# A change to a kernel

A Trainium2 kernel in raw Bass. Each change is traced through the code before it is run; then its result is given, and at the end why.

## The inputs

From the reference program:

~~~python
D_MODEL = 1024
BATCH = 1
SEQ = 512
DEPTH = 2
HEAD_DIM = 64
N_HEADS = D_MODEL // HEAD_DIM
N_MIXERS = 4
GROUP_HEADS = N_HEADS // N_MIXERS
GROUP_WIDTH = GROUP_HEADS * HEAD_DIM
D_FF = 4 * D_MODEL
NORM_EPS = 1e-6
Q_BLOCK = 128
NEG_INF = -1e30
FORCE = 1e30
TINY = 1e-30
N_BUCKETS = 32
MAX_DISTANCE = 128
N_BIAS_HEADS = 3 * GROUP_HEADS
MOBA_BLOCK = 256
MOBA_TOPK = 3
MOBA_Q_CHUNK = 64
NSA_KV_DIM = HEAD_DIM
CMP_LEN = 32
CMP_STRIDE = 16
CMP_HIDDEN = 256
SLC_LEN = 64
SLC_TOPN = 4
WINDOW = 512
DIFF_HALF = HEAD_DIM // 2
SPLIT_SIZES = ((GROUP_WIDTH,) * 3
               + (GROUP_WIDTH,) * 3
               + (GROUP_WIDTH,)
               + (NSA_KV_DIM,) * 6
               + (3 * GROUP_HEADS,)
               + (GROUP_WIDTH,) * 3)
D_IN = sum(SPLIT_SIZES)
D_FF_2 = 2816
D_POOL = 256
POOL_WINDOWS = (2, 4, 8, 16)
POOL_GROUP = D_POOL // len(POOL_WINDOWS)
D_CONV = 256
CONV_WIDTH = 3
NA_HEADS = 8
NA_HEAD_DIM = 64
D_NA = NA_HEADS * NA_HEAD_DIM
def setup_inputs(seed=0):
    out = dict(first_inputs(seed))
    for name, value in second_inputs(seed + 1).items():
        if name != "x":
            out[name + "_2"] = value
    return out
def setup_inputs(seed=0):
    import zlib
    import numpy as np
    out = dict(_drawn_inputs(seed))
    spreads = {}
    factors = {'cmp_pos_k': 23.094,
     'cmp_pos_v': 3.044,
     'diff_lambda': 15.2,
     'pool_scale_2': 3.249,
     'rpb_2': 64.0}
    for name, (base, spread) in spreads.items():
        noise = np.random.default_rng([zlib.crc32(name.encode()), seed]).standard_normal(out[name].shape)
        drawn = base * np.exp(spread * noise) if base else spread * noise
        out[name] = jnp.asarray(drawn.astype(out[name].dtype))
    for name, factor in factors.items():
        out[name] = (out[name] * factor).astype(out[name].dtype)
    return out
~~~

## The kernel

This version passes the check below. Parts that the changes do not touch are left out, as marked.

~~~python
import math
from collections import namedtuple
from contextlib import ExitStack
import numpy as np
import concourse.bass as bass
from concourse import mybir
ALU = mybir.AluOpType
ACT = mybir.ActivationFunctionType
AX = mybir.AxisListType
F32 = mybir.dt.float32
F32R = mybir.dt.float32r
P = 128
DEPTH = 2
SEQ = 512
D_MODEL = 1024
NT = SEQ // P
NC = D_MODEL // P
HEAD = 64
# ... lines 19 to 21 left out
D_FF = 4 * D_MODEL
# ... lines 23 to 31 left out
SLC_LEN, SLC_TOPN = 64, 4
N_SLC = SEQ // SLC_LEN
DIFF_HALF = HEAD // 2
# ... lines 35 to 51 left out
PART = 8
PARTS1 = D_FF // P // PART
PARTS2 = (8, 8, 6)
assert sum(PARTS2) * P == D_FF2
SLOTS = 4
BLOCKS_AT = 12 * SEQ
PIECE = NC * P
R_ATT, R_OUT = 8, NC // SLOTS
R_UP, R_DOWN = PART // SLOTS, NC // SLOTS
ROUND_OUT = R_ATT
ROUND_MLP = ROUND_OUT + R_OUT
R_PART1 = R_UP + R_DOWN
ROUNDS1 = ROUND_MLP + PARTS1 * R_PART1
# ... lines 65 to 72 left out
GP_SETUP = NC // 2
GP_MLP = 12 + NC
GP_PART1 = (PART + NC) // 2
GPS1 = GP_MLP + PARTS1 * GP_PART1
GP_FFN = sum(PARTS2) + len(PARTS2) * NC // 2
GP_NA = GP_FFN
# ... lines 79 to 82 left out
SPLITS1, SPLITS2 = 1, 4
# ... lines 84 to 101 left out
A_ORDER = ("c s w g p0 p1 C0 C1 v0 C2 C3 q0 C4 C5 k0 C6 C7 v1 "
           "q1 k1 v2 q2 k2 v3 q3 k3 v4 q4 k4 v5 q5 k5").split()
A_AT = {name: n for n, name in enumerate(A_ORDER)}
# ... lines 105 to 155 left out
    at, out = 0, {}
# ... lines 157 to 165 left out
def emit(nc, x_in, weights, const_in, bucket_in, par1_in, par2_in, table_in, rpb_in, out):
    with ExitStack() as ctx:
        def sb(name, shape, dtype=F32):
            return ctx.enter_context(nc.sbuf_tensor(name, shape, dtype))
        def sem(name):
            return ctx.enter_context(nc.semaphore(name))
        bias_rows = nc.dram_tensor("bias_rows", (12, SEQ + P), F32, kind="Internal").ap()
        bias_scratch = nc.dram_tensor("bias_scratch", (12, P, SEQ + P), F32, kind="Internal").ap()
        xT = sb("xT", [P, NC, SEQ])
        with ExitStack() as mixed_ctx:
            scaledH = mixed_ctx.enter_context(nc.sbuf_tensor("scaledH", [P, NC, SEQ], F32R))
        mixT = sb("mixT", [P, NC, SEQ])
        opH = sb("opH", [P, NC, SEQ], F32R)
        opL = sb("opL", [P, NC, SEQ], F32R)
        wraw = sb("wraw", [P, SLOTS, PIECE])
        wH = sb("wH", [P, SLOTS, PIECE], F32R)
        wL = sb("wL", [P, SLOTS, PIECE], F32R)
# ... lines 183 to 196 left out
        rows = sb("rows", [P, 2, SEQ])
# ... lines 198 to 207 left out
        def p1(name):
            return par1[:, PAR1[name][0]:PAR1[name][1]]
        def p2(name):
            return par2[:, PAR2[name][0]:PAR2[name][1]]
        ident, ones = c("ident"), c("ones")
# ... lines 213 to 220 left out
        side = cut(8 * SEQ).rearrange("p (i s) -> p i s", i=8)
# ... lines 222 to 272 left out
        squares = space[:, 16:16 + NC, :]
# ... lines 274 to 276 left out
        stat = rows[:, 1, :]
        square_sum, variance = space[:, 30, :], space[:, 31, :]
        last_square = space[:, 30, :]
# ... lines 280 to 302 left out
        def bank(name):
            return ctx.enter_context(nc.psum_tensor(name, [P, SEQ], F32))
        acc = [bank("acc0"), bank("acc1")]
        scp = [bank("score0"), bank("score1")]
        trp = [bank("trans0"), bank("trans1")]
        outp, spare = bank("outp"), bank("spare")
        w_loaded = [sem(f"w_loaded{s}") for s in range(SLOTS)]
        pieces_done, half_streamed = sem("pieces_done"), sem("half_streamed")
        evacuated = [sem("evacuated0"), sem("evacuated1")]
        const_rest = sem("const_rest")
        const_loaded, table_loaded = sem("const_loaded"), sem("table_loaded")
        x_loaded = [sem(f"x_loaded{t}") for t in range(NT)]
# ... lines 315 to 320 stand in the diff
        squares_added, ln_total, mean_squared, var_ready = (
            sem("squares_added"), sem("ln_total"), sem("mean_squared"), sem("var_ready"))
# ... lines 323 to 325 left out
        pe_end, act_end, dve_end, pool_end = sem("pe_end"), sem("act_end"), sem("dve_end"), sem("pool_end")
        x_turned, vec_ready, vec_copied, tab_set = (sem("x_turned"), sem("vec_ready"), sem("vec_copied"),
                                                            sem("tab_set"))
        scaled_hi, scaled_lo, out_done = sem("scaled_hi"), sem("scaled_lo"), sem("out_done")
        squared, summed, rstd_ready = sem("squared"), sem("summed"), sem("rstd_ready")
        chunk_squared, square_added = sem("chunk_squared"), sem("square_added")
        stat_ready, ln_stat_ready = sem("stat_ready"), sem("ln_stat_ready")
# ... lines 333 to 352 left out
        gate_exp, gate_folded = sem("gate_exp"), sem("gate_folded")
# ... lines 354 to 361 left out
        def settle(eng, *waits):
            waits = [(s, eng.compute_val(value)) for s, value in waits]
            eng.wait_ge(const_loaded, 16)
            for s, value in waits:
                eng.wait_ge(s, value)
        def begin(eng, stage):
            settle(eng, *[(end, stage) for end in (pe_end, act_end, dve_end, pool_end)])
        def finish(eng, end):
            eng.drain().then_inc(end, 1)
# ... lines 371 to 373 left out
        def x_bank(t, half):
            return (acc, trp)[t % 2][half]
        def x_part(a, t, half):
            return a[:, half * SLOTS:(half + 1) * SLOTS, t * P:(t + 1) * P]
        def by_key(bank, n):
            return bank[:, 0:n * P].rearrange("p (j s) -> p j s", s=P)
        def by_chunk(bank):
            return bank[:, :].rearrange("p (k s) -> p k s", k=SLOTS)
        @block.sync
        def _(sp):
            first = CONST["neg_rows"][1]
            sp.dma_start(const[:, 0:first], const_in[:, 0:first]).then_inc(const_loaded, 16)
            def piece(offset, width, slot, split):
                if split is not None:
                    sp.wait_ge(split_done, split)
# ... lines 389 to 437 left out
        def _(pe):
            def product(slot, rnd, accum, n=NC, hi=opH, lo=opL, ready=None):
                pe.wait_ge(split_done, rnd * SLOTS + slot + 1)
# ... lines 441 to 447 left out
                mm.then_inc(pieces_done, 1)
            def group(j, rnd, gp, n=NC, hi=opH, lo=opL, ready=None):
                pe.wait_ge(evacuated[j % 2], gp + j // 2)
                product(j, rnd, acc[j % 2], n, hi, lo, ready)
            def four(rnd, gp, n=NC, hi=opH, lo=opL, ready=None):
                for j in range(SLOTS):
                    group(j, rnd, gp, n, hi, lo, ready if j == 0 else None)
            def down(rounds, gps, hids, n):
# ... lines 456 to 462 stand in the diff
                for k in range(NC):
                    pe.wait_ge(op_hi, n * NC + (k + 1))
# ... lines 465 to 478 stand in the diff
                pe.wait_ge(split_done, rnd * SLOTS + (slot + 1))
                for k in range(n):
                    w = slice(k * P, (k + 1) * P)
                    pe.matmul(accum, wH[:, slot, w], hi[:, k, :], start=k == 0, stop=False)
                    pe.matmul(accum, wH[:, slot, w], lo[:, k, :], start=False, stop=False)
                    pe.matmul(accum, wL[:, slot, w], hi[:, k, :], start=False, stop=False)
                    if d == 2 and k == n - 4:
                        pe.wait_ge(evacuated[0], gp + 1)
                        pe.matmul(scp[0][:, :], ones, xT[:, 0, :], start=True, stop=True).then_inc(centre_summed, 1)
# ... lines 488 to 491 left out
                pe.matmul(accum, share[:, :], centre[:, :], start=False, stop=True).then_inc(pieces_done, 1)
            def keep_warm(rnd, count):
                pe.wait_ge(split_done, rnd * SLOTS + 1)
                for _ in range(count):
                    pe.matmul(spare[:, :], wH[:, 0, 0:P], wH[:, 0, 0:SEQ], start=True, stop=True)
            def norm(n, last, rnd):
                settle(pe, (stat_ready, n))
                pe.matmul(scp[0][:, :], ones, stat, start=True, stop=False)
                keep_warm(rnd, 3)
                pe.wait_ge(last_squared, last)
                pe.matmul(scp[0][:, :], ones, last_square, start=False, stop=True).then_inc(summed, 1)
                keep_warm(rnd, 13)
                finish(pe, pe_end)
            def layer_norm(m, rnd, gp):
# ... lines 506 to 508 left out
                pe.matmul(scp[0][:, :], ones, xT[:, NC - 1, :], start=False, stop=True).then_inc(ln_summed, 1)
                settle(pe, (ln_total, m + 1))
                pe.matmul(scp[1][:, :], ones, square_sum, start=True, stop=True).then_inc(ln_var, 1)
# ... lines 512 to 526 left out
            def attention(layer):
                at = layer * MAPS1
                done, gp = layer * (ROUNDS1 * SLOTS), layer * GPS1 + GP_SETUP
                def open_piece(name):
                    m = A_BANK[name]
                    pe.wait_ge(evacuated[m % 2], gp + m // 2)
                    pe.wait_ge(split_done, done + (A_AT[name] + 1))
                    return A_AT[name] % SLOTS, acc[m % 2][:, :]
                def piece(name, cuts=(2, 5, NC - 1)):
# ... lines 536 to 541 stand in the diff
                        elif name == STREAM[-1] and n == OUT_A - 1:
                            mm.then_inc(half_streamed, 1)
# ... lines 544 to 548 left out
                def landed(name):
                    m = A_BANK[name]
                    pe.wait_ge(evacuated[m % 2], gp + (m // 2 + 1))
# ... lines 552 to 559 left out
                def compress(n):
                    slot = A_AT[f"C{n}"] % SLOTS
                    pe.wait_ge(split_done, done + (A_AT[f"C{n}"] + 1))
                    for k in range(per):
                        l = n * per + k
                        w = slice(k * CMP_HIDDEN, (k + 1) * CMP_HIDDEN)
                        to = scp[0][:, 0:CMP_HIDDEN]
# ... lines 567 to 574 stand in the diff
                for i, to in ((1, trp[0]), (2, trp[1])):
                    for t in range(NT):
                        mm = pe.transpose(to[:, t * P:(t + 1) * P], side[:, i, t * P:(t + 1) * P], ident)
# ... lines 578 to 743 left out
            def na_piece(layer, n):
# ... lines 745 to 747 left out
                for k in range(NC):
# ... lines 749 to 752 left out
                    if k == NC - 1:
                        mm.then_inc(pieces_done, 1)
# ... lines 755 to 761 left out
            def neighbourhood(layer):
# ... lines 763 to 765 left out
                gp = layer * GPS2 + (GP_B2 + GP_NA)
                def scores(u):
# ... lines 768 to 770 left out
                    if t == 0:
                        for name in (f"q{pair}", f"k{pair}"):
                            pe.wait_ge(evacuated[NA_AT[name] % 2], gp + (NA_AT[name] // 2 + 1))
# ... lines 774 to 842 left out
            def turn_x(t):
                pe.wait_ge(x_loaded[t], 16)
                for k in range(NC):
                    half = k // SLOTS
                    if t >= 2 and k % SLOTS == 0:
                        pe.wait_ge(evacuated[half], t - 1)
                    at = t * D_MODEL + k * P
# ... lines 850 to 861 stand in the diff
            pe.wait_ge(tab_set, 1)
            pe.matmul(spare[0:12, 0:SEQ], tab33[:, :], bucket[:, 0:SEQ], start=True, stop=True)
# ... lines 864 to 878 stand in the diff
                attention(layer)
                rounds, gps = layer * ROUNDS1 + ROUND_MLP, layer * GPS1 + (GP_SETUP + GP_MLP)
                group(0, rounds, gps, NC, scaledH, scaledL, lambda k: (scaled_lo, layer * NC + (k + 1)))
                settle(pe, (stat_ready, layer * 2 + 1))
                pe.matmul(scp[0][:, :], ones, stat, start=True, stop=True).then_inc(summed, 1)
                for j in range(1, SLOTS):
                    group(j, rounds, gps, NC, scaledH, scaledL)
                with pe.Fori(1, R_UP) as r:
                    four(r + rounds, r * 2 + gps, NC, scaledH, scaledL)
                down(rounds + R_UP, gps + PART // 2, layer * (PARTS1 * PART), PART)
                with pe.Fori(1, PARTS1) as part:
                    rounds = layer * ROUNDS1 + part * R_PART1 + ROUND_MLP
                    gps = layer * GPS1 + part * GP_PART1 + (GP_SETUP + GP_MLP)
# ... lines 892 to 898 stand in the diff
                hids = layer * (2 * sum(PARTS2)) + DEPTH * PARTS1 * PART
                ffn(layer * SPLITS2 + (SPLIT_B2 - 1), rounds, gps, hids, layer * 3)
                layer_norm(layer * 3, rounds + ROUND_NA, gps + (GP_FFN - NC // 2))
                neighbourhood(layer)
                first_groups(layer * SPLITS2 + (SPLIT_B2 + 1), rounds + ROUND_OUT2, gps + GP_OUT2, acc)
# ... lines 904 to 918 left out
        def _(act):
            def copy(to, src, scale=1.0):
                return act.activation(to, src, ACT.Copy, scale=scale)
            def power(rs, src, scale, eps, n_ready):
                act.activation(rs, src, ACT.Ln, scale=scale, bias=eps)
                act.drain()
                act.activation(rs, rs, ACT.Exp, scale=-0.5).then_inc(n_ready, 1)
# ... lines 926 to 931 stand in the diff
                power(rows[:, 0, :], scp[0][:, :], 1.0 / D_MODEL, eps_norm, rstd_ready)
# ... lines 933 to 935 left out
            def centred_squares(m, gp, rounds):
                def next_high(d):
                    rnd, slot = rounds + d // SLOTS, d % SLOTS
                    act.wait_ge(w_loaded[slot], rnd * 16 + 32)
                    act.wait_ge(pieces_done, rnd * SLOTS + (slot + 1))
                    copy(wH[:, slot, :], wraw[:, slot, :]).then_inc(next_rounded, 1)
# ... lines 942 to 944 left out
                copy(centre[:, :], scp[0][:, :], -1.0 / P).then_inc(centre_ready, 1)
                next_high(2)
                for k in range(NC):
# ... lines 948 to 953 left out
                    act.activation(chunk_squares[:, k % 2, :], xT[:, k, :], ACT.Square).then_inc(ln_squared, 1)
            def layer_norm(m, at, which):
                act.wait_ge(ln_summed, m + 1)
                act.activation(variance, scp[0][:, :], ACT.Square, scale=1.0 / D_MODEL).then_inc(mean_squared, 1)
# ... lines 958 to 960 left out
                if m == 3 * DEPTH - 1:
                    for k in range(NC):
                        act.wait_ge(ln_scaled, m * NC + k + 1)
                        act.activation(xT[:, k, :], xT[:, k, :], ACT.Identity, bias=biases[k]).then_inc(out_ready, 1)
                    return
                for k in range(NC):
                    act.wait_ge(ln_scaled, m * NC + k + 1)
                    act.activation(opH[:, k, :], xT[:, k, :], ACT.Identity, bias=biases[k]).then_inc(op_hi, 1)
                for k in range(NC):
                    act.wait_ge(op_lo, at * NC + k + 1)
# ... lines 971 to 979 left out
            def attention(layer):
                at = layer * MAPS1
                done = layer * (ROUNDS1 * SLOTS)
                def high_for(n):
# ... lines 984 to 986 left out
                    copy(wH[:, slot, :], wraw[:, slot, :]).then_inc(high_done, 1)
                def out_of(name):
                    m = A_BANK[name]
                    act.wait_ge(pieces_done, done + (A_AT[name] + 1))
                    scale = 1.0
                    if name[0] == "v":
                        to = vT
                    elif name[0] in "qk":
                        core = int(name[1])
                        to = cores[core]["qk".index(name[0])]
                        if name[0] == "q":
                            scale = (DIFF_HALF if core in (2, 3) else HEAD) ** -0.5
                    elif name[0] == "p":
                        to, scale = side[:, 4 + int(name[1]), :], HEAD ** -0.5
                    else:
                        to = side[:, "cswg".index(name), :]
                    src = trp[m % 2] if name in "wg" else acc[m % 2]
                    copy(to, src[:, :], scale).then_inc(evacuated[m % 2], 1)
                    if name[0] == "v":
                        act.drain().then_inc(v_ready, 1)
                def values_by_key(core):
# ... lines 1008 to 1014 stand in the diff
                load_t5(t5_nsa, HEADS, HEADS, t5_loaded)
                load_stage_bias(0)
                for i, to, src in ((1, vs_nat, trp[0]), (2, vw_nat, trp[1])):
                    act.wait_ge(ns_turned, layer * 3 + i)
                    copy(flat2(to), src[:, :])
                    copy(side[HEAD:P, i, :], side[0:HEAD, i, :]).then_inc(ns_keys, 1)
                act.wait_ge(ns_turned, layer * 3 + 3)
                act.activation(gates, outp[:, :].rearrange("p (t g) -> p t g", t=NT)[:, :, 0:12], ACT.Exp,
                               scale=-1.0).then_inc(gate_exp, 1)
# ... lines 1024 to 1030 left out
                act.wait_ge(pieces_done, done + (A_AT["C7"] + 1))
                copy(rows[:, 1, 0:CMP_HIDDEN], scp[0][:, 0:CMP_HIDDEN]).then_inc(hid_out, 1)
# ... lines 1033 to 1040 left out
                act.activation(gt[:, :, 0:N_CMP], gx[:, :, 0:N_CMP], ACT.Square).then_inc(hid_sq, 1)
                act.wait_ge(hid_poly, layer + 1)
                act.activation(gt[:, :, 0:N_CMP], gt[:, :, 0:N_CMP], ACT.Exp,
                               scale=-2.0 * math.sqrt(2.0 / math.pi)).then_inc(hid_exp, 1)
# ... lines 1045 to 1064 left out
                copy(pcT, trp[1][:, :]).then_inc(pc_copied, 1)
                act.wait_ge(imp_ready, layer + 1)
                act.wait_ge(pc_turned, layer * 2 + 2)
                copy(pcT, trp[0][:, :]).then_inc(pc_copied, 1)
# ... lines 1069 to 1166 left out
            def neighbourhood(layer):
                mb = layer * (2 * NA_UNITS) + DEPTH * MAPS1
                tb = layer * (2 * NA_UNITS) + DEPTH * TRS1
                def out_of(n):
                    name = NA_ORDER[n]
                    act.wait_ge(pieces_done, layer * (ROUNDS2 * SLOTS) + ((ROUND_B2 + ROUND_NA) * SLOTS + n + 1))
                    q, kk, _ = na_qkv(int(name[1]))
                    src, done = (outp if n == 2 else acc[n % 2])[:, :], evacuated[n % 2]
                    by_row = src.rearrange("p (r c) -> p r c", r=GRID_H)
                    if name[0] == "q":
                        copy(q.rearrange("p (t r c) -> p r t c", r=GRID_H, t=NT),
                             src.rearrange("p (r t c) -> p r t c", r=GRID_H, t=NT), HEAD ** -0.5).then_inc(done, 1)
                    elif name[0] == "k":
                        copy(kk.rearrange("p (c r) -> p r c", r=GRID_H), by_row).then_inc(done, 1)
                    elif name[0] == "v":
                        copy(vT.rearrange("p (c r) -> p r c", r=GRID_H), by_row).then_inc(done, 1)
                        act.drain().then_inc(v_ready, 1)
                    else:
                        copy(side[:, int(name[1]), :], src).then_inc(done, 1)
# ... lines 1186 to 1198 left out
                def turned_out(u):
# ... lines 1200 to 1202 left out
                    for hh in range(2):
                        act.wait_ge(transposed, tb + (2 * u + hh + 1))
                        copy(turned_tile(hh, u % NT, first, n), by_key(trp[hh], n)).then_inc(pt_ready, 1)
# ... lines 1206 to 1222 left out
            def ffn(stage, rounds, count, m, at, which):
                def gate(r, j, src):
                    settle(act, (pieces_done, r * SLOTS + rounds * SLOTS + 2 * j + 1),
                           *[(evacuated[1], r * 2 + count)][j:])
                    act.activation(evac[:, j, :], src[:, :], ACT.Silu).then_inc(evacuated[0], 1)
                    act.drain().then_inc(silu_ready, 1)
                act.preload_act_table(ACT.Silu)
                for part, (r_gu, n) in enumerate(zip(R_GU, PARTS2)):
# ... lines 1231 to 1233 left out
                    with act.Fori(1 if part == 0 else 0, r_gu) as r:
                        for j in range(2):
                            gate(r, j, acc[0])
                    rounds, count = rounds + r_gu + R_DOWN, count + n + NC // 2
                act.preload_act_table_set("natural_log_exp_and_others")
                centred_squares(m, count - NC // 2, rounds - R_DOWN)
                layer_norm(m, at, which)
# ... lines 1241 to 1246 stand in the diff
            load_par1(0)
            act.wait_ge(const_loaded, 16)
            copy(share[:, :], ones, 1.0 / P)
# ... lines 1250 to 1257 stand in the diff
                    act.wait_ge(vec_ready, 1)
                    copy(vec[:, 0:SEQ], spare[0:12, 0:SEQ])
                    copy(vec[:, SEQ:SEQ + P], outp[0:12, 0:P])
# ... lines 1261 to 1266 stand in the diff
                begin(act, stage + ST_ATT)
                norm(layer * 2)
                norm_high(layer, mixT)
# ... lines 1270 to 1272 left out
                norm(layer * 2 + 1)
                with act.Fori(0, PARTS1) as part:
                    gps = layer * GPS1 + part * GP_PART1 + (GP_SETUP + GP_MLP)
# ... lines 1276 to 1283 stand in the diff
            norm_high(DEPTH, xT)
            finish(act, act_end)
            for layer in range(DEPTH):
                stage = layer * STAGES2 + ST_B2
                begin(act, stage + ST_FFN1)
                act.dma_start(par2[:, :], par2_in[bass.ds(layer, 1), :, 0:PAR2_W].rearrange("o p n -> p (o n)")
                              ).then_inc(par_loaded, 16)
# ... lines 1291 to 1309 left out
        def _(dve):
            def split(rnd, slot):
                dve.wait_ge(w_loaded[slot], rnd * 16 + 32)
                dve.wait_ge(pieces_done, rnd * SLOTS + slot + 1)
                split_piece(slot)
# ... lines 1315 to 1317 left out
            def low_part(slot):
                dve.drain()
                dve.tensor_tensor(wL[:, slot, :], wraw[:, slot, :], wH[:, slot, :].bitcast(F32), ALU.subtract
                                  ).then_inc(split_done, 1)
# ... lines 1322 to 1335 stand in the diff
                    dve.tensor_tensor(wL[:, d % SLOTS, :], wraw[:, d % SLOTS, :], wH[:, d % SLOTS, :].bitcast(F32),
                                      ALU.subtract).then_inc(split_done, 1)
# ... lines 1338 to 1360 left out
            def layer_norm(m, which, at):
# ... lines 1362 to 1365 left out
                def scale(k):
# ... lines 1367 to 1388 left out
                for k in range(NC):
                    settle(dve, (op_hi, at * NC + k + 1))
                    dve.scalar_tensor_tensor(opL[:, k, :], xT[:, k, :], biases[k], opH[:, k, :].bitcast(F32),
                                             ALU.add, ALU.subtract).then_inc(op_lo, 1)
# ... lines 1393 to 1397 left out
            def attention(layer):
                at = layer * MAPS1
                gp = layer * GPS1 + GP_SETUP
                def split_for(n):
                    slot = n % SLOTS
                    dve.wait_ge(high_done, layer * ((R_ATT + R_OUT) * SLOTS) + (n + 1))
                    dve.tensor_tensor(wL[:, slot, :], wraw[:, slot, :], wH[:, slot, :].bitcast(F32), ALU.subtract
                                      ).then_inc(split_done, 1)
# ... lines 1406 to 1669 left out
            def neighbourhood(layer):
                mb = layer * (2 * NA_UNITS) + DEPTH * MAPS1
                tb = layer * (2 * NA_UNITS) + DEPTH * TRS1
                gp = layer * GPS2 + (GP_B2 + GP_NA)
# ... lines 1674 to 1745 left out
            def add_tile(rounds, r, j, scale):
                dve.wait_ge(pieces_done, r * SLOTS + rounds * SLOTS + j + 1)
                tile = r * SLOTS + j
                x = xT[:, tile, :] if isinstance(tile, int) else xT[:, bass.ds(tile, 1), :].rearrange("p a s -> p (a s)")
                if scale is None:
                    ins = dve.tensor_tensor(x, acc[j % 2][:, :], x, ALU.add)
                else:
                    ins = dve.scalar_tensor_tensor(x, x, scale, acc[j % 2][:, :], ALU.mult, ALU.add)
                ins.then_inc(evacuated[j % 2], 1)
            def add_out(rounds, scale=None):
                with dve.Fori(0, R_OUT) as r:
                    for j in range(SLOTS):
                        add_tile(rounds, r, j, scale)
                        split(r + rounds, j)
# ... lines 1760 to 1766 left out
            def ffn(stage, rounds, silu, m, which, at, par_at=None):
                def hidden(r, j, src):
                    split(r + rounds, 2 * j)
                    dve.wait_ge(silu_ready, silu + r * 2 + j + 1)
                    dve.wait_ge(pieces_done, r * SLOTS + rounds * SLOTS + 2 * j + 2)
                    dve.scalar_tensor_tensor(raw[:, j, :], src[:, :], 0.5, evac[:, j, :], ALU.mult,
                                             ALU.mult).then_inc(evacuated[1], 1)
# ... lines 1774 to 1779 left out
                for part, (r_gu, n) in enumerate(zip(R_GU, PARTS2)):
# ... lines 1781 to 1788 left out
                    else:
                        add_centred(rounds + r_gu, m, None)
                        if par_at is not None:
                            dve.wait_ge(par_loaded, par_at)
# ... lines 1793 to 1804 left out
            for t in range(NT):
                if t < SLOTS - 1:
                    dve.wait_ge(w_loaded[t], 16)
# ... lines 1808 to 1816 stand in the diff
                gate = slice(A_AT["g"], A_AT["g"] + 1)
                gate_high, gate_low = (w[:, gate, :].rearrange("p s (k n) -> p (s k) n", k=NC) for w in (wH, wL))
                dve.drain()
# ... lines 1820 to 1829 stand in the diff
                        waits = [(pieces_done, rounds * SLOTS + (j + 1)), (rstd_ready, layer * 2 + 2)]
                        if j >= 2:
                            waits.append((relu_ready, tiles + (j - 1)))
                        settle(dve, *waits)
                        dve.scalar_tensor_tensor(evac[:, j % 2, :], acc[j % 2][:, :], 0.0, rows[:, 0, :],
                                                 ALU.max, ALU.mult).then_inc(evacuated[j % 2], 1)
                        dve.drain()
                        dve.tensor_tensor(raw[:, j % 2, :], evac[:, j % 2, :], evac[:, j % 2, :], ALU.mult)
# ... lines 1838 to 1848 stand in the diff
                ffn(stage + ST_FFN1, layer * ROUNDS2 + ROUND_B2, layer * (2 * sum(PARTS2)),
                    layer * 3, 0, layer * SPLITS2 + SPLIT_B2, layer * 16 + 16 * (DEPTH + 2))
# ... lines 1851 to 1857 left out
                split(out_rounds + 1, SLOTS - 1)
                finish(dve, dve_end)
                ffn(stage + ST_FFN2, layer * ROUNDS2 + (ROUND_B2 + ROUND_FFN2),
                    layer * (2 * sum(PARTS2)) + sum(PARTS2), layer * 3 + 2, 2, layer * SPLITS2 + (SPLIT_B2 + 3))
# ... lines 1862 to 1868 stand in the diff
                    pool.tensor_tensor(to, xT[:, k, :], xT[:, k, :], ALU.mult)
                    pool.drain()
                    if k > 0:
                        pool.tensor_tensor(stat, stat, to, ALU.add)
                pool.drain().then_inc(stat_ready, 1)
# ... lines 1874 to 1883 left out
            def window_means(i):
# ... lines 1885 to 1894 left out
                for w in POOL_WINDOWS[0:2 * i + 2]:
# ... lines 1896 to 1902 left out
                    if w in POOL_WINDOWS[2 * i:2 * i + 2]:
                        g = slice(HEAD * done, HEAD * (done + 1))
                        pool.tensor_tensor(pcT[g], pads[at][g, border:border + SEQ],
                                           c("inv_count")[g, i * SEQ:(i + 1) * SEQ], ALU.mult)
                        pool.drain()
# ... lines 1908 to 1913 stand in the diff
                begin(pool, stage + ST_ATT)
                pool.memset(cmp_bias[:, :, :, :], NEG)
# ... lines 1916 to 1923 left out
                for u, x in enumerate(UNITS):
# ... lines 1925 to 1928 left out
                    for hh in range(2):
# ... lines 1930 to 1934 left out
                        settle(pool, *waits)
                        pool.tensor_tensor(
# ... lines 1937 to 1939 left out
                            ALU.add).then_inc(sel_ready, 1)
                gps = layer * GPS1 + GP_SETUP
                for k in range(1, NC):
                    settle(pool, (chunk_squared, layer * NC + (k + 1)))
                    pool.tensor_tensor(stat, stat, chunk_squares[:, k % 2, :], ALU.add).then_inc(square_added, 1)
                    pool.drain()
                pool.drain().then_inc(stat_ready, 1)
# ... lines 1947 to 1951 left out
            for layer in range(DEPTH):
# ... lines 1953 to 1958 left out
                gp = layer * GPS2 + (GP_B2 + GP_NA)
# ... lines 1960 to 1983 left out
def _constants():
# ... lines 1985 to 1998 left out
    own = (np.arange(NT)[None, :, None] * P + p[:, :, None]) // SLC_LEN
# ... lines 2000 to 2025 left out
    at = np.concatenate([[0], np.cumsum(sizes)]).tolist()
# ... lines 2027 to 2053 left out
        for part in range(PARTS1):
# ... lines 2055 to 2105 left out
        at = (RPB_PAD - 1 + (np.arange(NA_HEADS) * RPB_H * RPB_W)[None, :, None, None]
              + ((GRID_H - 1 - row)[:, None, None, None] + np.arange(GRID_H)[None, None, :, None]) * RPB_W
              - col[:, None, None, None] + np.arange(NA_REACH)[None, None, None, :])
# ... lines 2109 to 2137 left out
~~~

## The check

Each version is built for the chip and then run in the instruction-level simulator with its race detector on. The run must end, and the outputs must be finite and agree with the reference within bounds. A version can fail by a data race, a semaphore race, a deadlock, NaN or inf, wrong values, a read of memory that it has not written, or a refusal by the build. The simulator fills memory that was never written with NaN and refuses most reads of bytes that still belong to an earlier tile.

## Change 1, to the kernel above

~~~diff
--- before.py
+++ after.py
@@ -315,6 +315,9 @@
         par_loaded, rpb_loaded = sem("par_loaded"), sem("rpb_loaded")
         split_done, high_done = sem("split_done"), sem("high_done")
         op_raw, op_hi, op_lo = sem("op_raw"), sem("op_hi"), sem("op_lo")
+        plain_hi, plain_lo = sem("plain_hi"), sem("plain_lo")
+        plain_hi_read, plain_lo_read = sem("plain_hi_read"), sem("plain_lo_read")
+        x_stat_ready = sem("x_stat_ready")
         last_squared, next_rounded = sem("last_squared"), sem("next_rounded")
         centre_summed, centre_ready, centre_out, first_centred = (
             sem("centre_summed"), sem("centre_ready"), sem("centre_out"), sem("first_centred"))
@@ -456,7 +459,7 @@
                 for r in range(R_DOWN):
                     four(r + rounds, r * 2 + gps, n, hidH, hidL,
                          (lambda k: (hid_ready, hids + k + 1)) if r == 0 else None)
-            def first_groups(n, rnd, gp, banks, folded=None):
+            def first_groups(n, rnd, gp, banks):
                 for j in range(2):
                     pe.wait_ge(evacuated[j], gp)
                 pe.wait_ge(split_done, rnd * SLOTS + len(banks))
@@ -465,14 +468,44 @@
                     w = slice(k * P, (k + 1) * P)
                     for j, bank in enumerate(banks):
                         pe.matmul(bank[:, :], wH[:, j, w], opH[:, k, :], start=k == 0, stop=False)
-                        if j != folded:
-                            pe.matmul(bank[:, :], wL[:, j, w], opH[:, k, :], start=False, stop=False)
+                        pe.matmul(bank[:, :], wL[:, j, w], opH[:, k, :], start=False, stop=False)
                 for j, bank in enumerate(banks):
                     for k in range(NC):
                         pe.wait_ge(op_lo, n * NC + (k + 1))
                         mm = pe.matmul(bank[:, :], wH[:, j, k * P:(k + 1) * P], opL[:, k, :],
                                        start=False, stop=k == NC - 1)
                     mm.then_inc(pieces_done, 1)
+            def plain_groups(layer, gp):
+                rnd, banks, gate = layer * ROUNDS1, acc + trp, A_AT["g"]
+                if layer == 0:
+                    for j in range(2):
+                        pe.wait_ge(evacuated[j], gp)
+                for k in range(NC):
+                    pe.wait_ge(plain_hi, layer * NC + (k + 1))
+                    w = slice(k * P, (k + 1) * P)
+                    for j in (2, 0, 1):
+                        if k == 0:
+                            pe.wait_ge(split_done, rnd * SLOTS + (j + 1))
+                            if j < 2:
+                                pe.wait_ge(evacuated[j], gp)
+                        pe.matmul(banks[j][:, :], wH[:, j, w], opH[:, k, :], start=k == 0, stop=False)
+                        pe.matmul(banks[j][:, :], wL[:, j, w], opH[:, k, :], start=False, stop=False)
+                    if k == SLOTS:
+                        pe.wait_ge(*((x_stat_ready, 1) if layer == 0 else (stat_ready, 2 * layer)))
+                        pe.matmul(scp[0][:, :], ones, stat, start=True, stop=True).then_inc(summed, 1)
+                pe.wait_ge(gate_folded, layer + 1)
+                for k in range(NC):
+                    pe.matmul(banks[gate][:, :], wH[:, gate, k * P:(k + 1) * P], opH[:, k, :], start=k == 0, stop=False
+                              ).then_inc(plain_hi_read, 1)
+                for j in range(gate + 1):
+                    for k in range(NC):
+                        pe.wait_ge(plain_lo, layer * NC + (k + 1))
+                        mm = pe.matmul(banks[j][:, :], wH[:, j, k * P:(k + 1) * P], opL[:, k, :],
+                                       start=False, stop=k == NC - 1)
+                        if k == NC - 1:
+                            mm.then_inc(pieces_done, 1)
+                        elif j == gate:
+                            mm.then_inc(plain_lo_read, 1)
             def centred_group(d, rounds, gp, n, hi, lo, m):
                 rnd, slot, accum = rounds + d // SLOTS, d % SLOTS, acc[d % 2][:, :]
                 pe.wait_ge(evacuated[d % 2], gp + d // 2)
@@ -536,6 +569,9 @@
                     slot, to = open_piece(name)
                     order = MIX_ORDER if name == STREAM[-1] else range(NC)
                     for n, k in enumerate(order):
+                        if name == "p0":
+                            pe.wait_ge(op_hi, layer * (SPLITS1 * NC) + (k + 1))
+                            pe.wait_ge(op_lo, layer * (SPLITS1 * NC) + (k + 1))
                         mm = three(to, slot, slice(k * P, (k + 1) * P), k, n == 0, n == NC - 1)
                         if n == NC - 1:
                             mm.then_inc(pieces_done, 1)
@@ -567,8 +603,7 @@
                         pe.matmul(to, blk[:, l, :], wH[:, slot, w], start=l == 0, stop=False)
                         mm = pe.matmul(to, blk[:, l, :], wL[:, slot, w], start=False, stop=l == CMP_LEN - 1)
                     mm.then_inc(pieces_done, 1)
-                pe.wait_ge(gate_folded, layer + 1)
-                first_groups(layer * SPLITS1, layer * ROUNDS1, gp, acc + trp, A_AT["g"])
+                plain_groups(layer, gp)
                 rest_of(pieces(("p0", "p1")))
                 landed("w")
                 landed("g")
@@ -850,12 +885,6 @@
                     mm = pe.transpose(x_bank(t, half)[:, k % SLOTS * P:(k % SLOTS + 1) * P], big[:, at:at + P], ident)
                     if k % SLOTS == SLOTS - 1:
                         mm.then_inc(x_turned, 1)
-            def sum_x(t):
-                pe.wait_ge(squared, 2 * t + 2)
-                for k in range(NC):
-                    mm = pe.matmul(scp[0][:, t * P:(t + 1) * P], ones, squares[:, k, t * P:(t + 1) * P],
-                                   start=k == 0, stop=k == NC - 1)
-                return mm
             pe.wait_ge(const_loaded, 16)
             turn_x(0)
             pe.wait_ge(table_loaded, 32)
@@ -864,15 +893,10 @@
             pe.matmul(outp[0:12, 0:P], tab33[:, :], bucket[:, SEQ:SEQ + P], start=True, stop=True
                       ).then_inc(vec_ready, 1)
             turn_x(1)
-            sum_x(0)
             turn_x(2)
-            sum_x(1)
             turn_x(3)
             pe.wait_ge(vec_copied, 1)
             finish(pe, pe_end)
-            sum_x(2)
-            sum_x(3).then_inc(summed, 1)
-            keep_warm(0, 8)
             finish(pe, pe_end)
             for layer in range(DEPTH):
                 stage = layer * STAGES1 + 1
@@ -892,7 +916,10 @@
                     with pe.Fori(0, R_UP) as r:
                         four(r + rounds, r * 2 + gps, NC, scaledH, scaledL)
                     down(rounds + R_UP, gps + PART // 2, layer * (PARTS1 * PART) + part * PART, PART)
-                norm(layer * 2 + 2, layer + 1, layer * ROUNDS1 + ROUNDS1)
+                if layer < DEPTH - 1:
+                    finish(pe, pe_end)
+                else:
+                    norm(layer * 2 + 2, 1, layer * ROUNDS1 + ROUNDS1)
             for layer in range(DEPTH):
                 stage = layer * STAGES2 + ST_B2
                 rounds, gps = layer * ROUNDS2 + ROUND_B2, layer * GPS2 + GP_B2
@@ -926,6 +953,8 @@
             def op_high(src, k, n=None):
                 if n is not None:
                     act.wait_ge(op_raw, n * NC + k + 1)
+                    if n < DEPTH:
+                        act.wait_ge(plain_hi_read, n * NC + (k + 1))
                 copy(opH[:, k, :], src[:, k, :]).then_inc(op_hi, 1)
             def norm(n):
                 act.wait_ge(summed, n + 1)
@@ -1008,7 +1037,8 @@
                     act.wait_ge(v_turned, layer * 6 + (core + 1))
                     copy(flat2(cores[core][2]), spare[:, :]).then_inc(v_copied, 1)
                 for name in ("c", "s", "w", "g", "p0", "p1"):
-                    out_of(name)
+                    if name[0] == "p":
+                        out_of(name)
                     high_for(A_AT[name])
                 act.wait_ge(const_rest, 16)
                 act.wait_ge(bias_stored[1], 16)
@@ -1241,6 +1271,9 @@
             def load_par1(layer):
                 act.dma_start(par1[:, :], par1_in[bass.ds(layer, 1)].rearrange("o p n -> p (o n)")
                               ).then_inc(par_loaded, 16)
+            def plain_high(k):
+                act.activation(opH[:, k, :], xT[:, k, :], ACT.Copy, scale=p1("norm_attn")[:, k:k + 1]
+                               ).then_inc(plain_hi, 1)
             act.preload_act_table_set("natural_log_exp_and_others")
             act.dma_start(bucket, bucket_in).then_inc(table_loaded, 16)
             act.dma_start(tab33[0:N_BUCKETS, :], table_in).then_inc(table_loaded, 16)
@@ -1250,8 +1283,13 @@
             copy(tab33[N_BUCKETS:N_BUCKETS + 1, :], c("neg_rows")[N_BUCKETS:N_BUCKETS + 1, :]).then_inc(tab_set, 1)
             for t in range(NT):
                 act.wait_ge(x_turned, 2 * t + 1)
-                act.activation(x_part(squares, t, 0), by_chunk(x_bank(t, 0)), ACT.Square).then_inc(squared, 1)
                 copy(x_part(xT, t, 0), by_chunk(x_bank(t, 0))).then_inc(evacuated[0], 1)
+                act.drain()
+                if t == NT - 1:
+                    act.wait_ge(par_loaded, 16)
+                    for k in range(SLOTS):
+                        plain_high(k)
+                act.activation(x_part(squares, t, 0), x_part(xT, t, 0), ACT.Square).then_inc(squared, 1)
                 settle(act, (evacuated[1], t + 1))
                 act.activation(x_part(squares, t, 1), x_part(xT, t, 1), ACT.Square).then_inc(squared, 1)
                 if t == 1:
@@ -1261,6 +1299,8 @@
                     act.drain().then_inc(vec_copied, 1)
                     act.wait_ge(vec_copied, 1)
                     act.dma_start(bias_rows[:, :], vec).then_inc(rows_stored, 16)
+            for k in range(SLOTS, NC):
+                plain_high(k)
             finish(act, act_end)
             for layer in range(DEPTH):
                 stage = layer * STAGES1 + 1
@@ -1276,8 +1316,14 @@
                     for j in range(PART):
                         settle(act, (evacuated[j % 2], gps + (j // 2 + 1)))
                         act.activation(hidH[:, j, :], evac[:, j % 2, :], ACT.Square).then_inc(relu_ready, 1)
-                settle(act, (evacuated[1], layer * GPS1 + (GPS1 + GP_SETUP)))
-                act.activation(last_square, xT[:, NC - 1, :], ACT.Square).then_inc(last_squared, 1)
+                if layer < DEPTH - 1:
+                    act.wait_ge(par_loaded, layer * 16 + 32)
+                    for k in range(NC):
+                        act.wait_ge(evacuated[k % 2], layer * GPS1 + (GPS1 + GP_SETUP - NC // 2) + (k // 2 + 1))
+                        plain_high(k)
+                else:
+                    settle(act, (evacuated[1], layer * GPS1 + (GPS1 + GP_SETUP)))
+                    act.activation(last_square, xT[:, NC - 1, :], ACT.Square).then_inc(last_squared, 1)
                 finish(act, act_end)
             begin(act, ST_FINAL)
             norm(2 * DEPTH)
@@ -1322,14 +1368,32 @@
             def low_parts(src, n):
                 for k in range(NC):
                     settle(dve, (op_hi, n * NC + k + 1))
+                    if n < DEPTH:
+                        dve.wait_ge(*((plain_lo_read, n * (NC - 1) + (k + 1)) if k < NC - 1 else
+                                      (pieces_done, n * (ROUNDS1 * SLOTS) + SLOTS)))
                     dve.tensor_tensor(opL[:, k, :], src[:, k, :], opH[:, k, :].bitcast(F32), ALU.subtract
                                       ).then_inc(op_lo, 1)
-            def norm(n, gain, to, at):
+            def norm(n, gain, to):
                 dve.wait_ge(rstd_ready, n + 1)
                 for k in range(NC):
                     dve.scalar_tensor_tensor(to[:, k, :], xT[:, k, :], gain[:, k:k + 1], rows[:, 0, :],
                                              ALU.mult, ALU.mult).then_inc(op_raw, 1)
-                low_parts(to, at)
+            def plain_low(n, k):
+                dve.wait_ge(plain_hi, n * NC + (k + 1))
+                dve.scalar_tensor_tensor(opL[:, k, :], xT[:, k, :], p1("norm_attn")[:, k:k + 1],
+                                         opH[:, k, :].bitcast(F32), ALU.mult, ALU.subtract).then_inc(plain_lo, 1)
+            def scaled_out(layer, name):
+                n = A_AT[name]
+                dve.wait_ge(pieces_done, layer * (ROUNDS1 * SLOTS) + (n + 1))
+                dve.tensor_tensor(side[:, n, :], (acc + trp)[n][:, :], rows[:, 0, :], ALU.mult
+                                  ).then_inc(evacuated[n % 2], 1)
+            def add_out_plain(rounds, n):
+                for j in range(NC):
+                    add_tile(rounds, j // SLOTS, j % SLOTS, None)
+                    if j > 0:
+                        plain_low(n, j - 1)
+                    split(rounds + j // SLOTS, j % SLOTS)
+                plain_low(n, NC - 1)
             def add_centred(rounds, m, scale):
                 def next_low(d):
                     dve.wait_ge(next_rounded, m * (NC - 1) + (d + 1))
@@ -1808,9 +1872,11 @@
                     split_piece(t)
                 dve.wait_ge(x_turned, 2 * t + 2)
                 dve.tensor_copy(x_part(xT, t, 1), by_chunk(x_bank(t, 1))).then_inc(evacuated[1], 1)
-            finish(dve, dve_end)
             dve.wait_ge(w_loaded[SLOTS - 1], 16)
             split_piece(SLOTS - 1)
+            for k in range(NC):
+                plain_low(0, k)
+            finish(dve, dve_end)
             for layer in range(DEPTH):
                 stage = layer * STAGES1 + 1
                 begin(dve, stage + ST_ATT)
@@ -1820,10 +1886,14 @@
                 dve.tensor_copy(gate_high[:, :, GATE_LOW:GATE_LOW + 3 * HEADS], gate_low[:, :, 0:3 * HEADS]
                                 ).then_inc(gate_folded, 1)
                 dve.wait_ge(par_loaded, layer * 16 + 16)
-                norm(layer * 2, p1("norm_attn"), mixT, layer * SPLITS1)
+                norm(layer * 2, p1("norm_attn"), mixT)
+                for name in ("c", "s", "w"):
+                    scaled_out(layer, name)
+                low_parts(mixT, layer * SPLITS1)
+                scaled_out(layer, "g")
                 attention(layer)
                 begin(dve, stage + ST_MLP)
-                with dve.Fori(0, PARTS1) as part:
+                def hidden_part(part):
                     rounds = layer * ROUNDS1 + part * R_PART1 + ROUND_MLP
                     tiles = layer * (PARTS1 * PART) + part * PART
                     for j in range(PART):
@@ -1838,11 +1908,17 @@
                         split(rounds + j // SLOTS, j % SLOTS)
                         dve.wait_ge(relu_ready, tiles + j + 1)
                         hidden_low(j, raw[:, j % 2, :])
-                    add_out(rounds + R_UP)
+                    return rounds + R_UP
+                plain = layer < DEPTH - 1
+                with dve.Fori(0, PARTS1 - plain) as part:
+                    add_out(hidden_part(part))
+                if plain:
+                    add_out_plain(hidden_part(PARTS1 - 1), layer + 1)
                 finish(dve, dve_end)
             begin(dve, ST_FINAL)
             dve.wait_ge(par_loaded, 16 * (DEPTH + 1))
-            norm(2 * DEPTH, p1("final_norm"), xT, DEPTH * SPLITS1)
+            norm(2 * DEPTH, p1("final_norm"), xT)
+            low_parts(xT, DEPTH * SPLITS1)
             finish(dve, dve_end)
             for layer in range(DEPTH):
                 stage = layer * STAGES2 + ST_B2
@@ -1862,7 +1938,7 @@
         @block.gpsimd
         def _(pool):
             def add_squares(layer, gp):
-                for k in range(NC - 1):
+                for k in range(NC if layer < DEPTH - 1 else NC - 1):
                     settle(pool, (evacuated[k % 2], gp + (k // 2 + 1)))
                     pool.drain()
                     to = stat if k == 0 else chunk_squares[:, k % 2, :]
@@ -1908,6 +1984,15 @@
                         pool.tensor_tensor(side[g, i, :], pcT[g], side[g, i, :], ALU.subtract)
                         done += 1
                 pool.drain().then_inc(pooled, 1)
+            for t in range(NT):
+                settle(pool, (squared, 2 * t + 2))
+                own = squares[:, :, t * P:(t + 1) * P]
+                pool.tensor_tensor(own[:, 0:4, :], own[:, 0:4, :], own[:, 4:8, :], ALU.add)
+                pool.drain()
+                pool.tensor_tensor(own[:, 0:2, :], own[:, 0:2, :], own[:, 2:4, :], ALU.add)
+                pool.drain()
+                pool.tensor_tensor(stat[:, t * P:(t + 1) * P], own[:, 0, :], own[:, 1, :], ALU.add)
+            pool.drain().then_inc(x_stat_ready, 1)
             finish(pool, pool_end)
             for layer in range(DEPTH):
                 stage = layer * STAGES1 + 1
~~~

### Trace

1. Hunks in order.
- New semaphores: plain_hi, plain_lo, plain_hi_read, plain_lo_read, x_stat_ready.
- PE: `first_groups` loses `folded`. `plain_groups` multiplies unnormalised x·gain (opH/opL) into acc0, acc1, trp0, trp1 and sums `stat` into scp[0]. "p0" gains op_hi/op_lo waits. `sum_x` and the layer-0 closing `norm` go.
- ACT: op_high waits plain_hi_read. `out_of` for c, s, w, g goes. `plain_high` writes opH at set-up and at the end of layer 0. Squares are now taken from xT.
- DVE: low_parts waits on reads. `plain_low` writes opL. `scaled_out` writes side[:, 0..3]. The last MLP part of layer 0 is peeled.
- Pool: eighth square in layer 0, and a tree sum of `squares` into `stat`.

2. Set-up xT. ACT copies half 0 of block t, drains, then squares from xT; the drain closes its own read after write. `plain_high(0..3)` runs at t=3, after the copies for t=0..3 and the drain, and after par_loaded ≥ 16. `plain_high(4..7)` runs after `settle(act, (evacuated[1], t + 1))` reached 4, so every DVE copy of half 1 has landed. Each x bank half now has one reader, whose increment is what turn_x awaits (`t - 1`: 1 at t=2, 2 at t=3).

3. Does `plain_low(0, k)` read xT, opH or par1 too early? It waits plain_hi ≥ k+1. ACT issued that after par_loaded and after its own copies, and for k = 4..7 after DVE's copies too, so all three reads are ordered through it. The DVE finish now follows plain_low; ACT's plain_high calls depend only on const_loaded, x_turned, par_loaded, evacuated and the vec steps, none of which needs dve_end. No cycle.

4. Pool sum. For t=0 it waits squared ≥ 2 and for t=3 squared ≥ 8. `own` is [P, 8, 128]; it folds 8→4→2→1 with drains between dependent adds, all in SBUF. ACT writes other columns meanwhile. Stat columns 0..511 are covered by four writes, and x_stat_ready follows a drain. PE waits it at k=4 before `ones × stat`. The formula matches the removed sum over eight chunks.

5. Count `summed`. Before: set-up 1, MLP 2, layer end 3, MLP 4, end 5. After: plain_groups(0) 1, MLP 2, plain_groups(1) 3, MLP 4, norm 5. ACT norms wait 1, 2, 3, 4, 5. stat_ready: attention 0 gives 1, add_squares(0) 2, then 3 and 4. plain_groups(1) waits 2 and the final norm waits 4. last_squared is raised once, and norm asks for 1. pe_end still gets two set-up finishes and one where the layer-0 norm finished.

6. Does stat hold all of x for layer 1? add_squares(0) now includes k=7, waiting evacuated[1] at gp + 4, the last tile. The separate last_square term is dropped only for that layer, which agrees. `rows[:, 1, 0:CMP_HIDDEN]` is overwritten by ACT only after pieces_done for C7, later than the PE read.

7. Banks. Layer 0 waits evacuated[0] and [1] ≥ GP_SETUP = 4, which covers acc and trp. In layer 1, j=2 opens trp0 without an evacuation wait; the printed MLP lines use acc and scp[0], and trp's attention readers lie before the MLP. acc0 and acc1 then wait `evacuated[j], gp`, with gp = GPS1 + 4, reached by add_tile 6 and 7. scp[0]'s rstd read precedes op_raw, op_hi and hence p0; compression pieces follow p0 in the stream.

8. Gate. wH[:, 3] is read only after gate_folded ≥ layer+1, which follows the DVE fold. DVE's begin needs pe_end raised before plain_groups, so there is no cycle. Bank 3 gets wH·opH, then wH·opL; the low weight is in the folded columns, as before.

9. Overwriting opH. The gate pass is the last reader of old opH and raises plain_hi_read at each k: layer 0 1..8, layer 1 9..16. op_high waits `n * NC + (k + 1)`, the same numbers. The last reader of old opL is j=3: k=0..6 raise plain_lo_read (1..7, then 8..14) and k=7 raises pieces_done to 4. low_parts waits `n * (NC - 1) + (k + 1)` and `+ SLOTS`. Earlier j precede on PE, whose matmuls the Trainium skill says start and complete in program order. PE p0 then waits op_hi and op_lo per chunk.

10. Does DVE's order deadlock? scaled_out c, s, w wait pieces_done 1, 2, 3, then low_parts, then g at 4. plain_groups raises these needing, from this step on, plain_lo and gate_folded among others, both already given. p0 needs evacuated[0] ≥ gp+2 (c, w) and p1 needs evacuated[1] ≥ gp+2 (s, g). ACT's p0/p1 increments come strictly later, so no wait has two possible sources. rows[:, 0, :] was awaited via rstd_ready. The column factor 1/rms commutes with the product over features, so side holds the same values. One PSUM input per DVE op is legal.

11. Removing out_of(c..g) also removes ACT waits on pieces_done ahead of high_for's overwrite of wH. Lines 984 to 986, inside high_for, are left out; nothing printed shows the wait missing, and the twin `next_high` has its own.

12. End of layer 0. add_tile j raises evacuated[j%2]; ACT plain_high(k) waits base + k//2 + 1 (k=0: +1, k=5: +3, k=7: +4), and DVE plain_low(j-1) comes after add_tile j. Progress holds. `par_loaded` ≥ 32 needs the second par1 load on ACT before it; the issuing line is left out, but DVE already awaited 32 for layer 1. Could hidH be opH, still read by the down groups? Its declaration is left out. ffn's Fori over parts needs the normalised input beside hidden tiles, which suggests separate buffers.

13. Peeling: `PARTS1 - plain` is 3 then 4. hidden_part(3) gives the same counts as constants, and split stays per slot after each tile.

14. Legality of ACT.Copy with a [P,1] scale: ACTIVATE takes pointer scale operands, per the Trainium skill; no printed line forbids it for Copy.

15. No printed line leads to a fault. The riskiest access is the rewrite of opH/opL under the gate product, closed by `plain_hi_read` and `plain_lo_read` with the pieces_done tail. Residual doubt lies with unseen high_for lines and buffer aliases. The forecast is a pass.

Verdict before the run: it passes the check (chance of passing: 77 in 100).

### Result

The version passed the check. It also gave the right result on a Trainium2 chip.

## Why change 1 passed

A near version failed with a data race:

~~~text
RaceCondition: Single-core race (core 0)
READ(xT) without proper synchronization with prior op WRITE(xT) which is Activation instruction #6, but this READ is only synchronized with Activation instructions through #0.
Prior Instruction I-12925 : ACT Activation wait:S[x_turned]>=1 out=[dt.float32@xT_set:[[4096, 128], [512, 4], [1, 128]]] in=[dt.float32@acc0_set:[[512, 128], [1, 512]], 0, 1, 0] func=ActivationFunctionType.Copy  update:S[evacuated0]++1
Current Instruction I-12926 : ACT Activation out=[dt.float32@big_set+8192:[[16384, 128], [512, 4], [1, 128]]] in=[dt.float32@xT_set:[[4096, 128], [512, 4], [1, 128]], 0, 1, 0] func=ActivationFunctionType.Square  update:S[squared]++1
~~~

From that version to this one:

~~~diff
--- before.py
+++ after.py
@@ -1285,4 +1285,5 @@
                 act.wait_ge(x_turned, 2 * t + 1)
                 copy(x_part(xT, t, 0), by_chunk(x_bank(t, 0))).then_inc(evacuated[0], 1)
+                act.drain()
                 if t == NT - 1:
                     act.wait_ge(par_loaded, 16)
~~~

The weakest place is the set-up loop. Each trip now copies half 0 of block t into xT and then squares from xT: `copy(x_part(xT, t, 0), ...)`, then `act.activation(x_part(squares, t, 0), x_part(xT, t, 0), ACT.Square)`. Both run on ScalarE, and no semaphore wait on the copy stands between them. The `act.drain()` supplies the order.

The near version lacked only that line. Its race report names the pair: I-12925, the Copy into xT waiting `x_turned` >= 1 (so t = 0), and I-12926, the Square reading the same region of xT. The rule shown by the message is that on ScalarE queue order alone does not order a write with a later read. The Trainium skill agrees: its VectorE page reports same-engine reads that came back stale with no semaphore between the two instructions, and its PSUM page says that a drain waits for the engine to go fully idle.

The kernel before the change needed no drain here, because its Square read the PSUM bank through `by_chunk(x_bank(t, 0))`. Half 1 is written by DVE and was always guarded by `settle(act, (evacuated[1], t + 1))`. At t = 3 the drain also stands before `plain_high(0..3)`, which read xT; that pair without the drain was not run separately. The near version was not run on a chip.

The trace in hindsight. The forecast was right. Step 2 decided it: "the drain closes its own read after write" is the very pair in the near version's message.

Step 12 has one false reason: "ffn's Fori over parts". `ffn` walks its parts with `for part, (r_gu, n) in enumerate(zip(R_GU, PARTS2))`; the layer-0 MLP before `plain_high` takes `scaledH`. Recounting the semaphore values in steps 2, 5, 9, 10 and 12 finds no error.

Steps 11 and 12 rested on left-out lines: inside `high_for`, the declaration of hidH, and the second par1 load. Step 10's gp+2 relies on A_BANK, also left out. The pass settles these under the race detector, and settles step 14's build doubt about Copy with a pointer scale.

To carry over. When a change moves an instruction's source from PSUM to the SBUF copy that the same engine has just written, look for a drain or a semaphore wait between that write and the read.
